# A change to a kernel

A Trainium2 kernel in Tile. Each change is traced through the code before it is run; then its result is given, and at the end why.

## The inputs

From the reference program:

~~~python
D_MODEL = 1024
BATCH = 1
SEQ = 1024
DEPTH = 1
DEC_BATCH = 8
DEC_SEQ = 8
PAST_LEN = 8192
PAGE_SIZE = 128
SGU_WIDTH = D_MODEL
SGU_GROUPS = 4
SGU_CHUNK = 128
MLSTM_WIDTH = D_MODEL
MLSTM_HEADS = 4
MLSTM_DK = MLSTM_WIDTH // MLSTM_HEADS
MLSTM_DV = MLSTM_WIDTH // MLSTM_HEADS
MLSTM_CHUNK = 128
POOL_WIDTH = D_MODEL
POOL_WINDOWS = (2, 4, 8, 16)
POOL_GROUPS = 4
POOL_BUF = 15
N_BRANCH = 3
EPS = 1e-6
IN_SIZES = (N_BRANCH * D_MODEL, SGU_WIDTH, SGU_WIDTH, SGU_WIDTH,
            MLSTM_WIDTH, MLSTM_WIDTH, MLSTM_WIDTH, MLSTM_WIDTH, MLSTM_WIDTH,
            MLSTM_HEADS, MLSTM_HEADS, POOL_WIDTH, POOL_WIDTH)
N_IN = sum(IN_SIZES)
kernel_name = "gated_sgu_mlstm_pool_decoder_step"
_first_inputs = setup_inputs
_narrow_inputs = setup_inputs
~~~

The reference program's inputs, by name, type and shape:

~~~text
x_prompt: float32 [1, 1024, 1024]
x_sample: float32 [8, 8, 1024]
c_prompt: float32 [1, 1024]
c_sample: float32 [8, 1024]
state_mlstm_C: float32 [1, 8, 4, 256, 256]
state_mlstm_n: float32 [1, 8, 4, 256]
state_mlstm_m: float32 [1, 8, 4]
state_pool: float32 [1, 8, 15, 1024]
w_mod: float32 [1, 1024, 3072]
b_mod: float32 [1, 3072]
norm_g: float32 [1, 1024]
w_in: float32 [1, 1024, 13320]
b_if: float32 [1, 8]
sgu_ln_g: float32 [1, 1024]
sgu_ln_b: float32 [1, 1024]
w_sgu: float32 [1, 4, 128, 128]
b_sgu: float32 [1, 4, 128]
mlstm_norm_g: float32 [1, 1024]
w_pool: float32 [1, 4, 256, 256]
pool_scale: float32 [1, 1024]
w_br_a: float32 [1, 1024, 1024]
w_br_b: float32 [1, 1024, 1024]
w_br_c: float32 [1, 1024, 1024]
w_out: float32 [1, 1024, 1024]
final_norm_g: float32 [1024]
~~~

## The kernel

This version passes the check below. Parts that the changes do not touch are left out, as marked.

~~~python
import numpy as np
import concourse.bacc as bacc
import concourse.bass as bass
import concourse.tile as tile
from concourse import mybir
from concourse.bass_utils import run_bass_kernel_spmd
F32 = mybir.dt.float32
F32R = mybir.dt.float32r
AF = mybir.ActivationFunctionType
ALU = mybir.AluOpType
PSUM = bass.MemoryType.PSUM
DRAM = bass.MemoryType.DRAM
D = 1024
TP = 1024
NB = 8
TS = 64
T = TP + TS
NH = 4
KT = 8
EPS = 1e-6
NEG = -1e30
GROUPS = ((0, 364), (364, 362), (726, 362))
# ... lines 23 to 25 left out
QK = 2
NQ = KT // QK
PW = 264
class Stream:
# ... lines 30 to 36 left out
    def add(self, src, cols=256):
# ... lines 38 to 42 left out
    def load(self):
        if self.nload >= len(self.loads):
            return
        ent = self.loads[self.nload]
        p, q, _ = ent
        t = self.kb.wraw.tile([128, QK, PW], F32, tag="raw", name=f"raw{self.nload}")
        self.kb.nc.sync.dma_start(t[:, :, : p["cols"]], p["src"][:, q * QK : (q + 1) * QK, :])
        ent[2] = t
        self.nload += 1
    def step(self):
        if self.nprep >= len(self.loads):
            return
        while self.nload < min(self.nprep + self.ahead, len(self.loads)):
            self.load()
        p, q, t = self.loads[self.nprep]
        kb = self.kb
        n = p["cols"]
        if p["hi"] is None:
            p["hi"] = kb.wsp.tile([128, KT, PW], F32R, tag="whi", name=f"whi{self.nprep}")
            p["lo"] = kb.wsp.tile([128, KT, PW], F32R, tag="wlo", name=f"wlo{self.nprep}")
        sl = slice(q * QK, (q + 1) * QK)
        hi = p["hi"][:, sl, :n]
        kb.A.copy(hi, t[:, :, :n])
        kb.V.tensor_tensor(out=p["lo"][:, sl, :n], in0=t[:, :, :n], in1=hi.bitcast(F32), op=ALU.subtract)
        p["done"] += 1
        self.loads[self.nprep][2] = None
        self.nprep += 1
        while self.nload < min(self.nprep + self.ahead, len(self.loads)):
            self.load()
    def need(self, p):
        while p["done"] < NQ:
            self.step()
# ... lines 75 to 77 left out
class Builder:
    def __init__(self, tc, ins, outs):
# ... lines 80 to 83 left out
        self.V = tc.nc.vector
        self.A = tc.nc.scalar
        self.G = tc.nc.gpsimd
        self.PE = tc.nc.tensor
# ... lines 88 to 90 left out
    def nm(self, s):
        self.uid += 1
        return f"{s}_{self.uid}"
    def slot(self, shape, dt=F32, name="s"):
        n = int(np.prod(shape[1:]))
        assert n <= SW, shape
        t = self.slots.tile([128, SW], dt, tag="s", name=self.nm(name))
        v = t[: shape[0], :n]
        if len(shape) == 3:
            v = v.rearrange("p (a b) -> p a b", b=shape[2])
        elif len(shape) == 4:
            v = v.rearrange("p (a b c) -> p a b c", b=shape[2], c=shape[3])
        return v
    def ps(self):
        return self.psum.tile([128, 512], F32, tag="ps", name=self.nm("ps"))
    def const(self, shape, name, dt=F32):
        return self.consts.tile(shape, dt, name=name)
    def cload(self, key, shape=None, src=None):
        src = self.i[key] if src is None else src
        t = self.const(list(shape or src.shape), "c_" + key)
        self.S.dma_start(t, src)
        return t
    def split(self, src, hi, lo):
        self.A.copy(hi, src)
        self.V.tensor_tensor(out=lo, in0=src, in1=hi.bitcast(F32), op=ALU.subtract)
# ... lines 116 to 120 left out
        self.G.tensor_tensor(out=y, in0=x, in1=self.mhalf[:p, :n], op=ALU.pow)
    def rsqrt_end(self, y, x, t):
        self.V.scalar_tensor_tensor(out=t, in0=y, scalar=-0.5, in1=x, op0=ALU.mult, op1=ALU.mult)
        self.V.tensor_tensor(out=t, in0=t, in1=y, op=ALU.mult)
        self.V.scalar_tensor_tensor(out=y, in0=t, scalar=1.5, in1=y, op0=ALU.add, op1=ALU.mult)
    def tick(self, n=1):
        for _ in range(n):
            while self.side:
# ... lines 129 to 131 left out
                except StopIteration:
                    self.side.pop(0)
            else:
                return
    def drain(self):
        while self.side:
            self.tick()
    def prep_some(self, panel, u, total):
        want = -(-NQ * (u + 2) // max(1, total - 1))
        nxt = self.st.queue.index(panel) + 1
        if nxt < len(self.st.queue):
            p = self.st.queue[nxt]
            while p["done"] < min(NQ, want):
                self.st.step()
    def b_panel(self, panel, acts, evac, nk=KT, kouter=False, hook=None):
        self.st.need(panel)
        hi, lo = panel["hi"], panel["lo"]
        units = [(f, g) for f in range(2) for g in range(3)]
        def mms(ps, f, g, k):
            g0, n = GROUPS[g]
            ah, al = acts[k]
            fs = slice(f * 128, f * 128 + 128)
            trip = ((hi, ah), (hi, al), (lo, ah))
            for j, (w, a) in enumerate(trip):
                self.PE.matmul(ps[:, :n], w[:, k, fs], a[:, g0 : g0 + n],
                               start=(k == 0 and j == 0), stop=(k == nk - 1 and j == 2))
        if kouter:
            pss = [self.ps() for _ in units]
            for k in range(nk):
                if hook is not None:
                    hook(k)
                for (f, g), p in zip(units, pss):
                    mms(p, f, g, k)
                self.prep_some(panel, k, nk)
            for (f, g), p in zip(units, pss):
                evac(f, g, p[:, : GROUPS[g][1]])
            return
        for u, (f, g) in enumerate(units):
            p = self.ps()
            for k in range(nk):
                mms(p, f, g, k)
            evac(f, g, p[:, : GROUPS[g][1]])
            self.prep_some(panel, u, len(units))
            self.tick()
    def a_panel(self, panel, acts, stack, evac, cols=256):
        self.st.need(panel)
        hi, lo = panel["hi"], panel["lo"]
        for t in range(9):
            p = self.ps()
            if t < 8:
                ts = slice(t * 128, t * 128 + 128)
                for k in range(KT):
                    ah, al = acts[k]
                    for j, (a, w) in enumerate(((ah, hi), (ah, lo), (al, hi))):
                        self.PE.matmul(p[:, :cols], a[:, ts], w[:, k, :cols],
                                       start=(k == 0 and j == 0), stop=(k == KT - 1 and j == 2))
                evac(t, p[:, :cols])
            else:
                for k in range(KT):
                    for j, w in enumerate((hi, lo)):
                        self.PE.matmul(p[:, :cols], stack[:, k, :], w[:, k, :cols],
                                       start=(k == 0 and j == 0), stop=(k == KT - 1 and j == 1))
                r = self.tmp.tile([64, PW], F32, tag="smp", name=self.nm("smp"), bufs=2)
                self.A.copy(r[:, :cols], p[64:128, :cols])
                self.V.tensor_tensor(out=r[:, :cols], in0=r[:, :cols], in1=p[0:64, :cols], op=ALU.add)
                evac(t, r[:, :cols])
            self.prep_some(panel, t, 9)
            self.tick()
    def build(self):
        tc = self.tc
        with (
            tc.tile_pool(name="consts", bufs=1) as self.consts,
            tc.tile_pool(name="wraw", bufs=5) as self.wraw,
            tc.tile_pool(name="wsp", bufs=2) as self.wsp,
            tc.tile_pool(name="tmp", bufs=3) as self.tmp,
            tc.tile_pool(name="slots", bufs=33) as self.slots,
            tc.tile_pool(name="psum", bufs=8, space=PSUM) as self.psum,
            tc.tile_pool(name="dram", bufs=1, space=DRAM) as self.dram,
# ... lines 210 to 214 left out
    def body(self):
        i = self.i
        self.st = st = Stream(self)
        pan = {}
        order = (["q"], ["va"], ["k"], ["v"], ["zb"], ["ob"])
        for (nm_,) in order:
            for n in range(4):
                g = nm_ == "zb" and n == 0
                src = i["w_zb0"] if g else i["w_in"][self.PANEL[nm_] + n]
                pan[nm_, n] = st.add(src, 264 if g else 256)
        for n in range(4):
            for nm_ in ("p", "zc"):
                pan[nm_, n] = st.add(i["w_in"][self.PANEL[nm_] + n])
        for n in range(4):
            for nm_ in ("u", "za"):
                pan[nm_, n] = st.add(i["w_in"][self.PANEL[nm_] + n])
        for n in range(12):
            pan["mg", n] = st.add(i["w_in"][self.PANEL["mg"] + n])
        for x in (2, 0, 1):
            for n in range(4):
                pan["br", x, n] = st.add(i["w_br"][x * 4 + n])
        for n in range(4):
            pan["out", n] = st.add(i["w_out"][n])
        self.pan = pan
        self.qd = self.dtile([8, 128, T], "qd")
# ... lines 240 to 244 left out
        self.yd = {x: [self.dtile([128, T], f"yd{x}_{f}") for f in range(8)] for x in (0, 2)}
# ... lines 246 to 253 left out
        self.merge_gates()
        self.finish()
    def start(self):
        i, V, A, G, PE, S = self.i, self.V, self.A, self.G, self.PE, self.S
        cT = self.cload("cT")
        raws, xs = {}, []
        def ssload(k):
            if k < KT:
                raws[k] = [self.slot([128, 4, 256], name="ss") for _ in range(2)]
                for j in range(2):
                    S.dma_start(raws[k][j], i["w_ms"][k, j])
        def xload():
            k = len(xs)
            x = self.slot([128, T], name="x")
# ... lines 268 to 291 stand in the diff
        self.mhalf = self.const([128, 16], "mhalf")
        G.memset(self.mhalf, -0.5)
        ones = self.const([128, 1], "ones")
        G.memset(ones, 1.0)
        self.scs = self.slot([128, KT, 64], F32R, name="scs")
        V.tensor_copy(self.scs, zero.unsqueeze(1).to_broadcast([128, KT, 64]))
        sc = self.const([128, KT, 9], "sc")
        A.activation(sc, cT, AF.Tanh, scale=0.5)
        V.scalar_tensor_tensor(out=sc, in0=sc, scalar=1.0, in1=cT, op0=ALU.add, op1=ALU.mult)
# ... lines 301 to 329 stand in the diff
                for j in range(2):
# ... lines 331 to 372 stand in the diff
            V.tensor_scalar(ms[:, :8], p[:, :8], 1.0 / D, EPS, ALU.mult, ALU.add)
            V.tensor_scalar(ms[:64, 8:9], p[:64, 8:9], 1.0 / D, EPS, ALU.mult, ALU.add)
            self.rsqrt(rs, ms, rt)
        def rms_rows():
            for b in range(3):
                p = self.ps()
                n = 0
                for t in range(4 * b, min(9, 4 * b + 4)):
                    m = 128 if t < 8 else 64
                    PE.matmul(p[:, n : n + m], rs[:m, t : t + 1].to_broadcast([m, 128]), self.ident[:m, :m],
# ... lines 383 to 477 stand in the diff
        def evac(f, g, ps):
            g0, w = GROUPS[g]
            if g == 0:
                st[f] = self.slot([128, T], name="row")
            if scale is None:
                self.A.copy(st[f][:, g0 : g0 + w], ps)
            else:
                self.A.mul(st[f][:, g0 : g0 + w], ps, scale)
            if g == 2:
                self.G.dma_start(dst[2 * n + f], st.pop(f))
        return evac
    def gen_gate(self):
        i, V, S, PE = self.i, self.V, self.S, self.PE
        row = self.slot([9, D], name="gate")
        bm = self.slot([9, D], name="bgate")
        S.dma_start(bm, i["bmodg"].partition_broadcast(9))
        yield
        for n in range(4):
            w = []
            for j in range(2):
                raw = self.slot([128, 4, 256], name="wg")
                S.dma_start(raw, i["w_mg"][n][:, j * 4 : j * 4 + 4, :])
                w.append([raw, self.slot([128, 4, 256], F32R, name="wgh"), self.slot([128, 4, 256], F32R, name="wgl")])
            yield
            for j in range(2):
                self.split(*w[j])
                yield
            p = self.ps()
            for k in range(KT):
                for j in (1, 2):
                    PE.matmul(p[:64, :256], self.scs[:, k, :], w[k // 4][j][:, k % 4, :],
                              start=(k == 0 and j == 1), stop=(k == KT - 1 and j == 2))
            r = row[:, n * 256 : n * 256 + 256]
            self.A.copy(r, p[32:41, :256])
            V.tensor_tensor(out=r, in0=r, in1=p[0:9, :256], op=ALU.add)
            V.tensor_tensor(out=r, in0=r, in1=bm[:, n * 256 : n * 256 + 256], op=ALU.add)
            yield
        V.tensor_scalar(row, row, 0.5, None, ALU.mult)
        self.G.dma_start(self.gated, row)
        yield
    def inputs_of_mixers(self):
        i, V, A, G, S = self.i, self.V, self.A, self.G, self.S
        sg = self.slot([128, 2, NH, 128], name="sgc")
        self.w_sguT, self.bsgu = sg[:, 0], sg[:, 1]
        S.dma_start(self.w_sguT, i["w_sguT"])
        self.w_sguS = self.cload("w_sguS")
        cm = self.slot([128, 128], name="keep")
        S.dma_start(cm, i["keep"])
        cms = self.slot([64, 64], name="keepS")
        S.dma_start(cms, i["keepS"])
        S.dma_start(self.bsgu, i["b_sgu"].partition_broadcast(128))
        self.maskp = self.cload("maskp")
        self.masks = self.cload("masks")
        self.bmask = self.cload("bmask")
        self.bif = self.cload("b_ifT")
        self.sm0 = self.cload("state_mT")
        self.n0 = self.cload("state_nT")
        self.ngc = self.cload("mnorm_gT")
# ... lines 536 to 542 stand in the diff
            V.tensor_tensor(out=self.w_sguS[:, g, :], in0=self.w_sguS[:, g, :], in1=cms, op=ALU.mult)
        V.tensor_scalar(self.bsgu, self.bsgu, 0.5, None, ALU.mult)
        V.tensor_scalar(self.ngc, self.ngc, 0.5, None, ALU.mult)
        V.tensor_scalar(self.psc, self.psc, 0.5, None, ALU.mult)
        self.va = [self.slot([128, D], name="va") for _ in range(9)]
        for n in range(4):
            def evac(t, src, n=n):
                m = src.shape[0]
                A.activation(self.va[t][:m, n * 256 : n * 256 + 256], src, AF.Gelu_apprx_tanh)
            self.a_panel(self.pan["va", n], self.h, self.hs, evac)
        self.drain()
        self.side = [self.gen_ln(), self.gen_sgu()]
        for n in range(4):
            self.b_panel(self.pan["k", n], self.h, self.evac_rows(n, self.kd, 0.0625))
        for n in range(4):
            self.a_panel(self.pan["v", n], self.h, self.hs, self.evac_tok(n, self.vd, "copy"))
        self.drain()
        self.gsb = self.const([128, 9, 8], "gsb")
        for n in range(4):
            if n == 1:
                self.side = [self.gen_gates()]
            self.a_panel(self.pan["zb", n], self.h, self.hs, self.evac_tok(n, self.zd, "silu"),
                         cols=264 if n == 0 else 256)
        for n in range(4):
            self.a_panel(self.pan["ob", n], self.h, self.hs, self.evac_tok(n, self.od, "tanh"))
        self.drain()
    def evac_tok(self, n, dst, kind):
        V, A = self.V, self.A
        st = {}
        def evac(t, src):
            m = src.shape[0]
            if t % 4 == 0:
                st[0] = self.slot([128, 4, 256], name="tok")
            out = st[0][:m, t % 4, :]
            v = src[:, :256]
            if kind == "copy":
                if m == 64:
                    V.tensor_copy(out, v)
                else:
                    A.copy(out, v)
            elif kind == "tanh":
                A.activation(out, v, AF.Tanh, scale=0.5)
            else:
                th = self.tmp.tile([128, 364], F32, tag="tt", name=self.nm("th"), bufs=4)
                A.activation(th[:m, :256], v, AF.Tanh, scale=0.5)
                V.scalar_tensor_tensor(out=out, in0=th[:m, :256], scalar=1.0, in1=v, op0=ALU.add, op1=ALU.mult)
                if src.shape[1] > 256:
                    A.copy(self.gsb[:m, t, :], src[:, 256:264])
            cs = slice(n * 256, n * 256 + 256)
            if t == 8:
                self.G.dma_start(dst[TP:T, cs], out)
            elif t % 4 == 3:
                r0 = (t - 3) * 128
                self.G.dma_start(dst[r0 : r0 + 512, cs].rearrange("(c p) f -> p c f", p=128), st[0])
        return evac
    def gen_ln(self):
        i, V, G, S = self.i, self.V, self.G, self.S
# ... lines 600 to 603 left out
        mv = self.const([128, 9, 2], "ln_mv")
        var = self.const([128, 9], "ln_var")
        rs = self.const([128, 9], "ln_rs")
        rt = self.const([128, 9], "ln_rt")
        V.memset(mv, 1.0)
        for t in range(9):
            m = 128 if t < 8 else 64
            b6 = self.tmp.tile([128, 2, 6], F32, tag="b6", name=self.nm("b6"))
# ... lines 612 to 618 left out
        for t in range(9):
            m = 128 if t < 8 else 64
            a = self.va[t][:m]
            V.tensor_scalar(a, a, mv[:m, t, 0:1], rs[:m, t : t + 1], ALU.subtract, ALU.mult)
# ... lines 623 to 627 left out
    def gen_sgu(self):
        V, G, PE = self.V, self.G, self.PE
        for f in range(8):
            g = f // 2
            fs = slice(f * 128, f * 128 + 128)
            s = self.slot([128, T], name="s")
            for b in range(3):
                p = self.ps()
                if b < 2:
                    for j in range(4):
                        PE.matmul(p[:, j * 128 : j * 128 + 128], self.va[b * 4 + j][:, fs], self.w_sguT[:, g, :],
                                  start=True, stop=True)
                    V.scalar_tensor_tensor(
                        out=s[:, b * 512 : b * 512 + 512].rearrange("p (c t) -> p c t", t=128),
                        in0=p.rearrange("p (c t) -> p c t", t=128), scalar=0.5,
                        in1=self.bsgu[:, g, :].unsqueeze(1).to_broadcast([128, 4, 128]), op0=ALU.mult, op1=ALU.add)
                else:
                    PE.matmul(p[:, :64], self.va[8][:64, fs], self.w_sguS[:, g, :], start=True, stop=True)
                    V.scalar_tensor_tensor(
                        out=s[:, TP:T].rearrange("p (c t) -> p c t", t=8),
                        in0=p[:, :64].rearrange("p (c t) -> p c t", t=8), scalar=0.5,
                        in1=self.bsgu[:, g, 0:8].unsqueeze(1).to_broadcast([128, 8, 8]), op0=ALU.mult, op1=ALU.add)
# ... lines 650 to 652 left out
    def gen_gates(self):
        i, V, A, G, PE, S = self.i, self.V, self.A, self.G, self.PE, self.S
        row = lambda nm_: self.slot([NH, T], name=nm_)
        kp, ng = row("kp"), row("ngr")
        S.dma_start(kp, i["rst"])
        S.dma_start(ng, i["rstneg"])
        ir, fr = row("ir"), row("fr")
        for which, dst in ((0, ir), (1, fr)):
            for b in range(3):
                p = self.ps()
                n = 0
                for t in range(b * 4, min(9, b * 4 + 4)):
                    m = 128 if t < 8 else 64
                    PE.transpose(p[:NH, n : n + m], self.gsb[:m, t, which * 4 : which * 4 + 4], self.ident[:m, :m])
# ... lines 667 to 669 left out
        ab = row("ab")
        V.scalar_tensor_tensor(out=ab, in0=fr, scalar=-1.0, in1=fr, op0=ALU.mult, op1=ALU.max)
        A.activation(ab, ab, AF.Exp, scale=-1.0)
        yield
        A.activation(ab, ab, AF.Ln, bias=1.0)
        V.scalar_tensor_tensor(out=fr, in0=fr, scalar=0.0, in1=ab, op0=ALU.min, op1=ALU.subtract)
# ... lines 676 to 679 left out
        V.tensor_tensor(out=ir, in0=ir, in1=b, op=ALU.subtract)
# ... lines 681 to 684 left out
        mc = self.const([NH, 17], "mc")
        mo = self.const([NH, 8], "mo")
        me = self.const([NH, 16], "me")
        dec = self.const([NH, 16], "dec")
        mns = self.const([NH, 8], "mns")
        V.memset(mc, 0.0)
        V.tensor_tensor_scan(mo, cm[:, 127:TP:128], b[:, 127:TP:128], 0.0, ALU.max, ALU.add)
# ... lines 692 to 695 left out
        parts = ((0, 8, 128, 0), (TP, 8, 8, 8))
# ... lines 697 to 699 left out
        def col(r, p):
            o, c, l, j = p
            return r[:, j : j + c].unsqueeze(2).to_broadcast([NH, c, l])
# ... lines 703 to 706 left out
        V.tensor_copy(me[:, 0:8], m[:, 127:TP:128])
        V.tensor_copy(me[:, 8:16], m[:, TP + 7 : T : 8])
        V.tensor_tensor(out=dec, in0=mc[:, :16], in1=me, op=ALU.subtract)
        A.activation(dec, dec, AF.Exp)
        G.dma_start(self.decd, dec)
        V.tensor_tensor(out=mns, in0=me[:, 8:16], in1=b[:, TP + 7 : T : 8], op=ALU.add)
# ... lines 713 to 715 left out
        for p in parts:
            V.tensor_tensor(out=view(wi, p), in0=col(mc, p), in1=view(m, p), op=ALU.subtract)
# ... lines 718 to 720 left out
        V.tensor_tensor(out=b, in0=b, in1=m, op=ALU.add)
        A.activation(b, b, AF.Exp, scale=-1.0)
# ... lines 723 to 729 left out
        for p in parts:
            V.tensor_tensor(out=view(we, p), in0=view(ir, p), in1=col(me, p), op=ALU.subtract)
        A.activation(we, we, AF.Exp)
        yield
        self.cols = self.const([128, 3, 9, NH], "cols")
        pc = self.ps()
        for q, r in enumerate((ir, b, we)):
# ... lines 737 to 742 left out
        pv = pc[:, :108].rearrange("p (q t h) -> p q t h", t=9, h=NH)
# ... lines 744 to 749 left out
    def pool_branch(self):
        i, V, A, G, S = self.i, self.V, self.A, self.G, self.S
        npp = self.const([128, 8, PB], "npp")
        nps = self.slot([128, 8, 8, PB], name="nps")
        for g in range(4):
# ... lines 755 to 760 left out
            def evac_p(f, gr, ps, g=g, pbs=pbs, pss=pss):
                g0, n = GROUPS[gr]
# ... lines 763 to 775 left out
            def gen_pool(g=g, w=w, pbs=pbs, pss=pss, gates=gates, wsl=wsl):
                pooled = {}
                for f in range(2):
                    pb, sb = pbs[f], pss[f]
                    cur, cs = pb, sb
                    bufs = [self.slot([128, 16 + TP], name="pa") for _ in range(2 if w > 2 else 1)]
# ... lines 782 to 805 left out
                    hi = self.slot([128, T], F32R, name="phi")
                    lo = self.slot([128, T], F32R, name="plo")
# ... lines 808 to 810 left out
                for f in range(2):
                    for gr in range(3):
                        g0, n = GROUPS[gr]
                        p = self.ps()
                        fs = slice(f * 128, f * 128 + 128)
                        for k in range(2):
                            ah, al = pooled[k]
# ... lines 818 to 830 left out
            def evac_z(f, gr, ps, g=g, gates=gates):
                g0, n = GROUPS[gr]
# ... lines 833 to 838 left out
    def merge_gates(self):
        V, A, G, S = self.V, self.A, self.G, self.S
        self.side += [self.gen_prompt(), self.gen_sample()]
        for n in range(4):
# ... lines 843 to 845 left out
            def evac_u(f, g, ps):
                g0, w = GROUPS[g]
# ... lines 848 to 851 left out
            def evac_za(f, g, ps, n=n):
                g0, w = GROUPS[g]
# ... lines 854 to 863 left out
        for n in range(12):
            st = {}
            def evac(f, g, ps, n=n):
                g0, w = GROUPS[g]
# ... lines 868 to 881 left out
        for _ in range(3):
            self.prep_tile(x)
    def prep_tile(self, x):
# ... lines 885 to 887 left out
        raw = self.slot([128, T], name="yraw")
        self.S.dma_start(raw, self.ybd[k] if x == 1 else self.yd[x][k])
        hi = self.slot([128, T], F32R, name="yhi")
        lo = self.slot([128, T], F32R, name="ylo")
        self.split(raw, hi, lo)
        self.acts[x].append((hi, lo))
    def free_and_prep(self, cur, x):
        def hook(k):
            if k > 1:
                self.prep_tile(x)
        return hook
    def lstm_tail(self, c, m, t1, st6, den, zb):
        V, G = self.V, self.G
        sm = self.tmp.tile([128, 8, NH], F32, tag="lsm", name=self.nm("lsm"), bufs=2)
# ... lines 902 to 905 left out
        V.tensor_tensor(out=r, in0=den[:m], in1=self.cols[:m, 1, c, :], op=ALU.max)
        V.reciprocal(r, r)
        V.tensor_tensor(out=v, in0=r, in1=r, op=ALU.mult)
        V.tensor_tensor(out=v, in0=v, in1=mv[:m, :, 1], op=ALU.mult)
        V.tensor_scalar(v, v, EPS, None, ALU.add)
        self.rsqrt(rs, v, rt)
        V.tensor_tensor(out=rs, in0=rs, in1=r, op=ALU.mult)
# ... lines 913 to 915 left out
        V.tensor_tensor(out=t1[:m], in0=t1[:m], in1=zb[:m], op=ALU.mult)
        yield
    def lstm_out(self, m, t1, t0):
        V, G, PE = self.V, self.G, self.PE
        tf = t1.rearrange("p h e -> p (h e)")
        yb = self.slot([128, 8, 128], name="yb")
        for j in range(2):
            p = self.ps()
            pv = p.rearrange("p (f t) -> p f t", t=128)
# ... lines 925 to 930 left out
    def weights_rows(self, c, m, t0, mask):
        rb = self.slot([128, 2, NH, m], name="rb")
# ... lines 933 to 935 left out
    def gen_prompt(self):
        V, A, G, PE, S = self.V, self.A, self.G, self.PE, self.S
# ... lines 938 to 953 left out
        nxt = loads(0)
        yield
        for c in range(8):
            q, k, rb = nxt
# ... lines 958 to 983 left out
            if c < 7:
                nxt = loads(c + 1)
# ... lines 986 to 1027 left out
    def gen_sample(self):
        i, V, A, G, PE, S = self.i, self.V, self.A, self.G, self.PE, self.S
# ... lines 1030 to 1033 left out
        rb = self.weights_rows(c, m, t0, self.masks)
# ... lines 1035 to 1039 left out
        V.tensor_tensor(out=rb[:m, 0], in0=rb[:m, 0], in1=self.masks.unsqueeze(1).to_broadcast([m, NH, m]), op=ALU.add)
# ... lines 1041 to 1051 left out
        V.tensor_tensor(out=E[:, 1], in0=p[:m, : NH * m].rearrange("p (h t) -> p h t", t=m), in1=E[:, 0], op=ALU.mult)
# ... lines 1053 to 1089 left out
        den = self.tmp.tile([128, NH], F32, tag="den", name=self.nm("den"), bufs=2)
        no = self.const([128, NH, 8, 2], "no")
        qz = [self.slot([128, SW], F32R, name="qz") for _ in range(2)]
        for d in range(2):
            G.tensor_copy(qz[d].rearrange("p (a b) -> p a b", b=64), self.zero.unsqueeze(1).to_broadcast([128, 17, 64]))
        yield
        pair, spl, kms, pns = {}, {}, {}, {}
        def load(n):
            if n >= 16:
                return
            h, b2 = divmod(n, 4)
            Ct = pair[n] = self.slot([128, 2, 2, 258], name="C0")
            for b in range(2):
                S.dma_start(Ct[:, b, :, 0:256], i["state_C"][2 * b2 + b, h].rearrange("(d p) e -> p d e", p=128))
            G.tensor_copy(Ct[:, :, :, 256], self.n0[:, h, 2 * b2 : 2 * b2 + 2, :])
            G.memset(Ct[:, :, :, 257:258], 0.0)
        def head(h):
# ... lines 1107 to 1113 left out
            km = kms[h] = [self.slot([96, 4, 256], F32R, name="km") for _ in range(2)]
            for b in range(8):
                V.tensor_scalar(km[b // 4][:, b % 4, :], kst[b // 4][:, h, :].bitcast(F32), self.bmask[:, b % 4 : b % 4 + 1], None, ALU.mult)
        def parts(x):
# ... lines 1118 to 1120 left out
            self.split(pair[x // 2][:, x % 2], Cs[:, 0], Cs[:, 1])
        def finish_head(h):
            pn = pns.pop(h)
            r = t1[:, h, :]
            V.tensor_tensor(out=r, in0=r, in1=pn[0:64, :258], op=ALU.add)
            u = self.tmp.tile([64, PW], F32, tag="smp", name=self.nm("smp"), bufs=2)
            A.copy(u[:, :258], pn[64:128, :258])
            V.tensor_tensor(out=r, in0=r, in1=u[:, :258], op=ALU.add)
            A.activation(den[:m, h : h + 1], t1[:, h, 256:257], AF.Abs, scale=2.0)
        load(0)
        load(1)
# ... lines 1132 to 1135 left out
        for x in range(32):
            h, bb = divmod(x, 8)
            Ct, Cs = pair[x // 2][:, bb % 2], spl.pop(x)
            if bb == 0:
                pns[h] = self.ps()
            for d in range(2):
                for j in range(2):
                    PE.matmul(pns[h][:, :258], qz[d][:, bb * 128 : bb * 128 + 128], Cs[:, j, d, :],
                              start=(bb == 0 and d == 0 and j == 0), stop=(bb == 7 and d == 1 and j == 1))
            pu = []
            for d in range(2):
                p = self.ps()
                PE.matmul(p[:, :258], kms[h][bb // 4][:, bb % 4, d * 128 : d * 128 + 128], vst[bb // 4][:, h, :],
                          start=True, stop=True)
                pu.append(p)
# ... lines 1151 to 1155 left out
            if bb % 2:
                G.tensor_copy(no[:, h, bb - 1 : bb + 1, :], pair.pop(x // 2)[:, :, :, 256])
                load(x // 2 + 2)
            if bb == 7:
                kms.pop(h)
# ... lines 1161 to 1177 left out
    def finish(self):
        i, V, A, G, S = self.i, self.V, self.A, self.G, self.S
# ... lines 1180 to 1183 left out
        for xi, x in enumerate((2, 0, 1)):
            if x == 1:
                self.drain()
            for n in range(4):
                mg = {}
                def evac(f, g, ps, x=x, xi=xi, n=n):
                    g0, w = GROUPS[g]
# ... lines 1191 to 1196 left out
                    m = mg[f][:, g0 : g0 + w]
                    d = merged[ft][:, g0 : g0 + w]
# ... lines 1199 to 1203 left out
                    if xi == 2 and g == 2:
                        hi = self.slot([128, T], F32R, name="mhi")
                        lo = self.slot([128, T], F32R, name="mlo")
                        self.split(merged.pop(ft), hi, lo)
                        mh[ft] = (hi, lo)
                acts = self.acts[x]
                if n < 3 or xi == 2:
                    self.b_panel(self.pan["br", x, n], acts, evac)
                else:
                    y = (2, 0, 1)[xi + 1]
                    if y == 1:
                        self.drain()
                    self.prep_y(y)
                    self.b_panel(self.pan["br", x, n], acts, evac, kouter=True, hook=self.free_and_prep(acts, y))
                    while len(self.acts[y]) < KT:
# ... lines 1219 to 1221 left out
        acts = [mh[k] for k in range(KT)]
        mstack = self.slot([128, KT, 128], F32R, name="mstack")
        for k in range(KT):
            A.copy(mstack[:, k, 0:64], acts[k][0][:, TP:].bitcast(F32))
            A.copy(mstack[:, k, 64:128], acts[k][1][:, TP:].bitcast(F32))
# ... lines 1227 to 1234 left out
        for t in range(9):
# ... lines 1236 to 1238 left out
            xo.append(r)
        ssq = self.const([128, 9, 4], "ssq")
        fin = self.const([128, 9, 4], "fin")
        def final(t, stage):
# ... lines 1243 to 1248 left out
            elif stage == 1:
# ... lines 1250 to 1253 left out
        for n in range(4):
            cs = slice(n * 256, n * 256 + 256)
            def evac(t, src, n=n, cs=cs):
                m = src.shape[0]
                gt = gp if t < 8 else gs
                tt = self.tmp.tile([128, 364], F32, tag="tt", name=self.nm("tt"), bufs=4)
                V.tensor_tensor(out=tt[:m, :256], in0=gt[:m, cs], in1=src, op=ALU.mult)
                V.tensor_tensor(out=xo[t][:m, cs], in0=xo[t][:m, cs], in1=tt[:m, :256], op=ALU.add)
                t2 = self.tmp.tile([128, 364], F32, tag="tt", name=self.nm("tt"), bufs=4)
                A.activation(t2[:m, :256], xo[t][:m, cs], AF.Square, accum_out=ssq[:m, t, n : n + 1])
                if n == 3:
                    for stage in (2, 1, 0):
                        if 0 <= t - stage:
                            final(t - stage, stage)
            self.a_panel(self.pan["out", n], acts, mstack, evac)
        final(7, 2)
        final(8, 1)
        final(8, 2)
_BLOCKS = (("mg", 0, 12), ("u", 3072, 4), ("va", 4096, 4), ("za", 5120, 4), ("q", 6144, 4), ("k", 7168, 4),
           ("v", 8192, 4), ("ob", 9216, 4), ("zb", 10240, 4), ("p", 11272, 4), ("zc", 12296, 4))
_PANEL = {}
_n = 0
for _name, _c0, _cnt in _BLOCKS:
# ... lines 1277 to 1282 stand in the diff
    L = {}
    tok = np.concatenate([a["x_prompt"][0], a["x_sample"].reshape(TS, D)], 0)
    L["x_tok"] = tok
    L["xT"] = tok.T.reshape(8, 128, T)
    c = np.concatenate([a["c_prompt"], a["c_sample"]], 0)
    L["cT"] = c.T.reshape(8, 128, 9).transpose(1, 0, 2)
    wm = a["w_mod"][0]
    L["w_ms"] = wm[:, :2048].reshape(2, 4, 128, 2, 8, 128).transpose(4, 0, 2, 1, 3, 5).reshape(8, 2, 128, 4, 256)
    sel = np.zeros((64, 9), f)
    sel[np.arange(9), np.arange(9)] = 1.0
    sel[32 + np.arange(9), np.arange(9)] = 1.0
    L["sel"] = sel
    def panels(w):
        n = w.shape[1] // 256
# ... lines 1297 to 1304 left out
    L["w_in"] = panels(np.concatenate([wi[:, c0 : c0 + 256 * n] for _, c0, n in _BLOCKS], 1))
# ... lines 1306 to 1338 left out
    first[0:TP:128] = True
    first[TP::8] = True
# ... lines 1341 to 1347 left out
def kernel(**inputs):
# ... lines 1349 to 1354 left out
    for n, (k, s) in enumerate(_OUTS.items()):
        outs[k] = nc.dram_tensor(f"out_{n}_dram", s, F32, kind="ExternalOutput").ap()
    with tile.TileContext(nc) as tc:
        Builder(tc, ins, outs).build()
    r = run_bass_kernel_spmd(nc, [arrays], core_ids=[0])
    g = {k: np.asarray(r.results[0][f"out_{n}_dram"]) for n, k in enumerate(_OUTS)}
    return (
        g["y"][:TP].reshape(1, TP, D),
        g["y"][TP:].reshape(NB, 8, D),
# ... lines 1364 to 1373 left out
~~~

## The check

Each version is built for the chip and then run in the instruction-level simulator with its race detector on. The run must end, and the outputs must be finite and agree with the reference within bounds. A version can fail by a data race, a semaphore race, a deadlock, NaN or inf, wrong values, a read of memory that it has not written, or a refusal by the build. The simulator fills memory that was never written with NaN and refuses most reads of bytes that still belong to an earlier tile. Tile gives a tile its slot at its first write; tiles of one tag take their slots in the order in which the code first writes them, while other ready work may be reordered; a deadlock over slots is found when the kernel is built. The race detector takes semaphore waits and drains, with what follows from them, as order. Queue order serves between TensorE's matmuls and transposes, except in the row-tile case below; on another engine it does not order a compute instruction's write after an earlier compute instruction's read, whatever the distance. It also counts as data races, when nothing orders them, two engines on one PSUM bank and 32-partition quadrant, reads included; two matmuls from different row tiles of one tiling mode into one bank and quadrant; and two Pool instructions in which different Q7 cores both read or both write the same 16 partitions, the cores being counted from each operand's start partition. A wait on an engine's compute instruction covers its earlier compute instructions. Most reads of SBUF or PSUM bytes last written under another tensor's name are refused, padding included.

## Change 1, to the kernel above

~~~diff
--- before.py
+++ after.py
@@ -268,24 +268,18 @@
             S.dma_start(x, i["xT"][k])
             xs.append(x)
         ssload(0)
-        xload()
+        sel = self.cload("sel")
         bmod = self.cload("bmodT")
         ng = self.cload("norm_gT")
-        sel = self.cload("sel")
-        self.st.load()
-        ssload(1)
-        xload()
-        xload()
-        self.st.load()
-        ssload(2)
-        xload()
-        xload()
-        self.st.load()
-        ssload(3)
-        xload()
-        xload()
-        self.st.load()
-        xload()
+        nss = 1
+        for what in self.ORDER_DMA:
+            if what == "m":
+                ssload(nss)
+                nss += 1
+            elif what == "x":
+                xload()
+            else:
+                self.st.load()
         self.ident = self.cload("ident")
         zero = self.zero = self.const([128, 64], "zero")
         G.memset(zero, 0.0)
@@ -301,29 +295,23 @@
         V.tensor_scalar(sc, sc, 0.5, None, ALU.mult)
         A.copy(self.scs[:, :, 0:9], sc)
         V.tensor_tensor(out=self.scs[:, :, 32:41], in0=sc, in1=self.scs[:, :, 0:9].bitcast(F32), op=ALU.subtract)
-        V.tensor_scalar(bmod[:, 1, :], bmod[:, 1, :], 1.0, None, ALU.add)
         am = self.const([128, KT, 9], "am")
         sm = self.const([128, KT, 9], "sm")
-        wsp, pmod, xsp = {}, {}, {}
-        acc = self.slot([128, T], name="acc")
-        panel = self.pan["q", 0]
+        xsp, xas = [], {}
+        sqs = []
         smp = slice(TP, T)
         bview = lambda ap: ap.rearrange("p (b j) -> p b j", j=8)
         bcol = lambda ap: ap.unsqueeze(2).to_broadcast([128, 8, 8])
+        wsp, pmod = {}, {}
         def split_mod(k):
-            if k >= KT:
-                return
-            raw = raws.pop(k)
             wsp[k] = []
             for j in range(2):
                 hi = self.slot([128, 4, 256], F32R, name="ssh")
                 lo = self.slot([128, 4, 256], F32R, name="ssl")
-                self.split(raw[j], hi, lo)
+                self.split(raws[k][j], hi, lo)
                 wsp[k].append((hi, lo))
-            ssload(k + 4)
+            raws.pop(k)
         def mul_mod(k):
-            if k >= KT:
-                return
             p = pmod[k] = self.ps()
             w = wsp.pop(k)
             for kk in range(KT):
@@ -331,42 +319,44 @@
                     PE.matmul(p[:64, :256], self.scs[:, kk, :], w[kk // 4][j][:, kk % 4, :],
                               start=(kk == 0 and j == 0), stop=(kk == KT - 1 and j == 1))
         def copy_mod(k):
-            if k < KT:
-                t = self.tmp.tile([64, PW], F32, tag="smp", name=self.nm("smp"), bufs=2)
-                A.copy(t[:, :256], pmod[k][:64, :256])
-                pmod[k] = t
+            t = self.tmp.tile([64, PW], F32, tag="smp", name=self.nm("smp"), bufs=2)
+            A.copy(t[:, :256], pmod[k][:64, :256])
+            pmod[k] = t
         def turn_mod(k):
-            if k >= KT:
-                return
             t = pmod.pop(k)
             p = self.ps()
             for j in range(2):
                 PE.matmul(p[:, j * 16 : j * 16 + 9], t[:, j * 128 : j * 128 + 128], sel, start=True, stop=True)
             V.tensor_scalar(sm[:, k, :], p[:, 0:9], bmod[:, 0, k : k + 1], None, ALU.add)
             V.tensor_scalar(am[:, k, :], p[:, 16:25], bmod[:, 1, k : k + 1], ng[:, k : k + 1], ALU.add, ALU.mult)
+        def scale_x(k):
             x = xs[k]
-            V.tensor_scalar(x[:, :TP], x[:, :TP], am[:, k, 0:1], None, ALU.mult)
-            V.tensor_tensor(out=bview(x[:, smp]), in0=bview(x[:, smp]), in1=bcol(am[:, k, 1:9]), op=ALU.mult)
+            xa = xas[k] = self.slot([128, T], name="xa")
+            V.tensor_scalar(xa[:, :TP], x[:, :TP], am[:, k, 0:1], None, ALU.mult)
+            V.tensor_tensor(out=bview(xa[:, smp]), in0=bview(x[:, smp]), in1=bcol(am[:, k, 1:9]), op=ALU.mult)
             hi = self.slot([128, T], F32R, name="xhi")
             lo = self.slot([128, T], F32R, name="xlo")
-            self.split(x, hi, lo)
-            xsp[k] = (hi, lo)
+            xsp.append((hi, lo))
+            A.copy(hi, xa)
+        def low_x(k):
+            V.tensor_tensor(out=xsp[k][1], in0=xas[k], in1=xsp[k][0].bitcast(F32), op=ALU.subtract)
         def square(k):
-            if k >= KT:
-                return
+            x = xs[k]
+            xs[k] = None
+            sq = self.slot([128, T], name="sq") if k else None
             if k == 0:
-                A.activation(acc, xs[0], AF.Square)
+                sqs.append(self.slot([128, T], name="acc"))
+                A.activation(sqs[0], x, AF.Square)
             else:
-                sq = self.slot([128, T], name="sq")
-                A.activation(sq, xs[k], AF.Square)
-                G.tensor_tensor(out=acc, in0=acc, in1=sq, op=ALU.add)
+                A.activation(sq, x, AF.Square)
+                G.tensor_tensor(out=sqs[0], in0=sqs[0], in1=sq, op=ALU.add)
         rs = self.const([128, 9], "rs")
         rb = self.slot([128, T], name="rb")
         def rms_sum():
             p = self.ps()
             for t in range(9):
                 m = 128 if t < 8 else 64
-                PE.matmul(p[:m, t : t + 1], acc[:, t * 128 : t * 128 + m], ones, start=True, stop=True)
+                PE.matmul(p[:m, t : t + 1], sqs[0][:, t * 128 : t * 128 + m], ones, start=True, stop=True)
             ms = self.const([128, 9], "ms")
             rt = self.const([128, 9], "rt")
             V.memset(ms, 1.0)
@@ -383,95 +373,138 @@
                               start=True, stop=True)
                     n += m
                 A.copy(rb[:, b * 512 : b * 512 + n], p[:, :n])
-        square(0)
-        split_mod(0)
-        mul_mod(0)
-        square(1)
-        split_mod(1)
-        copy_mod(0)
-        turn_mod(0)
-        mul_mod(1)
-        square(2)
-        split_mod(2)
-        sums = [self.ps() for _ in range(6)]
-        self.st.need(panel)
-        hi, lo = panel["hi"], panel["lo"]
-        def mms(k, us):
-            for u in us:
-                f, (g0, n) = u // 3, GROUPS[u % 3]
-                fs = slice(f * 128, f * 128 + 128)
-                ah, al = xsp[k]
-                for j, (w, a) in enumerate(((hi, ah), (hi, al), (lo, ah))):
-                    PE.matmul(sums[u][:, :n], w[:, k, fs], a[:, g0 : g0 + n],
-                              start=(k == 0 and j == 0), stop=(k == KT - 1 and j == 2))
-        for k in range(KT):
-            copy_mod(k + 1)
-            mms(k, range(0, 3))
-            turn_mod(k + 1)
-            mms(k, range(3, 6))
-            xsp.pop(k)
-            mul_mod(k + 2)
-            split_mod(k + 3)
-            if k == 0:
-                square(3)
-                square(4)
-            if k == 1:
-                square(5)
-                square(6)
-                square(7)
-            if k == 4:
-                rms_sum()
-            if k == 5:
-                rms_rows()
-        ssp = self.const([128, KT, 2, 10], "ssp", F32R)
-        V.tensor_copy(ssp.rearrange("p k j b -> p k (j b)"), zero[:, 0:20].unsqueeze(1).to_broadcast([128, KT, 20]))
-        self.split(sm, ssp[:, :, 0, 0:9], ssp[:, :, 1, 0:9])
-        p = self.ps()
-        for f in range(2):
-            for k in range(KT):
-                for j, w in enumerate((hi, lo)):
-                    PE.matmul(p[:, f * 32 : f * 32 + 20], w[:, k, f * 128 : f * 128 + 128],
-                              ssp[:, k].rearrange("p j b -> p (j b)"),
-                              start=(k == 0 and j == 0), stop=(k == KT - 1 and j == 1))
-        sw = self.const([128, 2, 9], "sw")
-        sl = self.const([128, 2, 9], "sl")
-        pv = p[:, 0:64].rearrange("p (f x) -> p f x", x=32)
-        A.copy(sl, pv[:, :, 10:19])
-        V.tensor_tensor(out=sw, in0=sl, in1=pv[:, :, 0:9], op=ALU.add)
-        rows = [self.slot([128, T], name="row") for _ in range(2)]
-        for u in range(6):
-            f, (g0, n) = u // 3, GROUPS[u % 3]
-            r = rows[f][:, g0 : g0 + n]
-            V.tensor_tensor(out=r, in0=rb[:, g0 : g0 + n], in1=sums[u][:, :n], op=ALU.mult)
-            e = min(TP, g0 + n)
-            A.activation(rows[f][:, g0:e], rows[f][:, g0:e], AF.Identity, bias=sw[:, f, 0:1])
-            if u % 3 == 2:
-                V.tensor_tensor(out=bview(rows[f][:, smp]), in0=bview(rows[f][:, smp]), in1=bcol(sw[:, f, 1:9]), op=ALU.add)
-                G.dma_start(self.qd[f], rows[f])
+        def mms(w, sums, k):
+            ah, al = xsp[k]
+            for part in (0, 1):
+                for u in range(6):
+                    f, (g0, n) = u // 3, GROUPS[u % 3]
+                    fs = slice(f * 128, f * 128 + 128)
+                    for j, (ww, a) in enumerate(((1, al),) if part else ((1, ah), (0, ah))):
+                        PE.matmul(sums[u][:, :n], w["hi" if ww else "lo"][:, k, fs], a[:, g0 : g0 + n],
+                                  start=(k == 0 and part == 0 and j == 0), stop=(k == KT - 1 and part == 1))
         self.h = []
         self.hs = self.slot([128, KT, 128], F32R, name="hstack")
+        def h_scale(k):
+            if k < KT:
+                x = xas[k]
+                (V, G)[k % 2].tensor_tensor(out=x, in0=x, in1=rb, op=ALU.mult)
         def make_h(k):
-            x = xs[k]
-            xs[k] = None
-            V.tensor_tensor(out=x, in0=x, in1=rb, op=ALU.mult)
+            if k >= KT:
+                return
+            x = xas.pop(k)
             V.tensor_tensor(out=bview(x[:, smp]), in0=bview(x[:, smp]), in1=bcol(sm[:, k, 1:9]), op=ALU.add)
             hh = self.slot([128, T], F32R, name="hhi")
             hl = self.slot([128, T], F32R, name="hlo")
             A.activation(hh[:, :TP], x[:, :TP], AF.Identity, bias=sm[:, k, 0:1])
             A.copy(hh[:, smp], x[:, smp])
+            h_scale(k + 2)
             V.scalar_tensor_tensor(out=hl[:, :TP], in0=x[:, :TP], scalar=sm[:, k, 0:1], in1=hh[:, :TP].bitcast(F32),
                                    op0=ALU.add, op1=ALU.subtract)
             V.tensor_tensor(out=hl[:, smp], in0=x[:, smp], in1=hh[:, smp].bitcast(F32), op=ALU.subtract)
             G.tensor_copy(self.hs[:, k, 0:64], hh[:, smp].bitcast(F32))
             G.tensor_copy(self.hs[:, k, 64:128], hl[:, smp].bitcast(F32))
             self.h.append((hh, hl))
-        def hook(k):
-            if k == 0:
-                make_h(0)
-            if k + 1 < KT:
-                make_h(k + 1)
-        self.st.need(self.pan["q", 1])
-        self.b_panel(self.pan["q", 1], self.h, self.evac_rows(1, self.qd), kouter=True, hook=hook)
+        def shift_mm(w):
+            p = self.ps()
+            for k in range(KT):
+                for j in ("hi", "lo"):
+                    PE.matmul(p[:64, :256], self.scs2[:, k, :], w[j][:, k, :256],
+                              start=(k == 0 and j == "hi"), stop=(k == KT - 1 and j == "lo"))
+            t = self.tmp.tile([64, PW], F32, tag="smp", name=self.nm("smp"), bufs=2)
+            A.copy(t[:, :256], p[:64, :256])
+            return t
+        def shift_turn(t):
+            p = self.ps()
+            for j in range(2):
+                PE.matmul(p[:, j * 16 : j * 16 + 9], t[:, j * 128 : j * 128 + 128], sel, start=True, stop=True)
+            sw = self.tmp.tile([128, 2, 9], F32, tag="sw", name=self.nm("sw"), bufs=2)
+            V.tensor_copy(sw, p[:, 0:32].rearrange("p (f x) -> p f x", x=16)[:, :, 0:9])
+            return sw
+        def raw_rows(sums):
+            rows = [self.slot([128, T], name="row") for _ in range(2)]
+            for u in range(6):
+                f, (g0, n) = u // 3, GROUPS[u % 3]
+                if u % 2:
+                    V.tensor_copy(rows[f][:, g0 : g0 + n], sums[u][:, :n])
+                else:
+                    A.copy(rows[f][:, g0 : g0 + n], sums[u][:, :n])
+            return rows
+        def finish_rows(n, rows, sw, f):
+            r = rows[f]
+            G.tensor_tensor(out=r, in0=r, in1=rb, op=ALU.mult)
+            A.activation(r[:, :TP], r[:, :TP], AF.Identity, bias=sw[:, f, 0:1])
+            V.tensor_tensor(out=bview(r[:, smp]), in0=bview(r[:, smp]), in1=bcol(sw[:, f, 1:9]), op=ALU.add)
+            G.dma_start(self.qd[2 * n + f], r)
+        w0, w1 = self.pan["q", 0], self.pan["q", 1]
+        sums = [self.ps() for _ in range(6)]
+        seq = self.ORDER_PE
+        nxt = {"m": 0, "x": 0}
+        todo = list(seq)
+        ready = []
+        def prepare():
+            if not todo:
+                return
+            what = todo.pop(0)
+            k = nxt[what]
+            nxt[what] += 1
+            if what == "m":
+                split_mod(k)
+            else:
+                scale_x(k)
+            ready.append((what, k))
+        prepare()
+        prepare()
+        V.tensor_scalar(bmod[:, 1, :], bmod[:, 1, :], 1.0, None, ALU.add)
+        turned = 0
+        while ready:
+            what, k = ready.pop(0)
+            if what == "m":
+                mul_mod(k)
+                copy_mod(k)
+                if k:
+                    turn_mod(k - 1)
+                    turned = k
+                prepare()
+            else:
+                low_x(k)
+                if turned == KT - 1:
+                    turn_mod(KT - 1)
+                    turned = KT
+                prepare()
+                square(k)
+                self.st.step()
+                mms(w0, sums, k)
+        self.scs2 = self.slot([128, KT, 64], F32R, name="scs2")
+        V.tensor_copy(self.scs2, zero.unsqueeze(1).to_broadcast([128, KT, 64]))
+        A.copy(self.scs2[:, :, 0:9], sm)
+        V.tensor_tensor(out=self.scs2[:, :, 32:41], in0=sm, in1=self.scs2[:, :, 0:9].bitcast(F32), op=ALU.subtract)
+        rows = raw_rows(sums)
+        sums = [self.ps() for _ in range(6)]
+        sw = []
+        for k in range(KT):
+            mms(w1, sums, k)
+            if k == 1:
+                t = shift_mm(w0)
+            if k == 2:
+                sw.append(shift_turn(t))
+                rms_sum()
+            if k == 3:
+                rms_rows()
+            if k > 3:
+                self.st.step()
+        t = shift_mm(w1)
+        sw.append(shift_turn(t))
+        for f in range(2):
+            finish_rows(0, rows, sw[0], f)
+        rows = raw_rows(sums)
+        for f in range(2):
+            finish_rows(1, rows, sw[1], f)
+        h_scale(0)
+        h_scale(1)
+        for k in range(KT):
+            xsp[k] = None
+            make_h(k)
+        self.b_panel(self.pan["q", 2], self.h, self.evac_rows(2, self.qd))
         self.side = [self.gen_gate()]
     def evac_rows(self, n, dst, scale=None):
         st = {}
@@ -536,7 +569,7 @@
         self.psc = self.cload("pool_scaleT")
         self.invc = self.const([128, NH, 16], "invc")
         S.dma_start(self.invc, i["invcnt"].partition_broadcast(128))
-        for n in range(2, 4):
+        for n in range(3, 4):
             self.b_panel(self.pan["q", n], self.h, self.evac_rows(n, self.qd))
         for g in range(NH):
             V.tensor_tensor(out=self.w_sguT[:, g, :], in0=self.w_sguT[:, g, :], in1=cm, op=ALU.mult)
@@ -1277,6 +1310,8 @@
     _PANEL[_name] = _n
     _n += _cnt
 Builder.PANEL = _PANEL
+Builder.ORDER_DMA = "mmmmmmwxmxwxxwxxwxx"
+Builder.ORDER_PE = "mmmmmmmxmxxxxxxx"
 def _layout(x):
     a = {k: np.asarray(v) for k, v in x.items()}
     f = np.float32
~~~

### Trace

1. The hunks, in order.
 - Front DMAs: `ORDER_DMA` drives `ssload`, `xload` and `self.st.load()`. Tag "s" slots and tag "raw" are touched.
 - Modulation: guards go, `split_mod` no longer calls `ssload(k + 4)`, and new slots `xa`, `xhi`, `xlo`, `acc`, `sq` appear. `ssp` goes.
 - Projections: q panels 0 and 1 both accumulate in six `sums` banks. `scs2`, `shift_mm`, `shift_turn` (tmp tag "sw", bufs 2), `raw_rows`, `finish_rows` and `h_scale` are added.
 - End of `start`: `b_panel` on q 2 runs there, before `self.side = [self.gen_gate()]`.
 - `inputs_of_mixers`: `range(2, 4)` becomes `range(3, 4)`.
 - Two order strings are added.

2. Order strings. "mmmmmmwxmxwxxwxxwxx" holds 7 m, 8 x and 4 w. With `ssload(0)` that makes ss 0..7, x 0..7 and four raw loads. "mmmmmmmxmxxxxxxx" holds 8 m and 8 x. No index runs over.

3. Is `am` ready for each `scale_x(k)`? x0 is prepared while m5 is processed, after `turn_mod(4)`. x1 is prepared while x0 is processed (turned = 6), and x2 while m7 is processed, after `turn_mod(6)`. The pop of x1 finds `turned == KT - 1` and runs `turn_mod(7)`. x7 is prepared at the pop of x6. Closed by `if turned == KT - 1`.

4. Slots in `start`, with 33 available. The front takes 16 ss + 8 x + scs = 25. `split_mod(0)` takes 4, giving 29, and releases 2, giving 27. `split_mod(1)` reaches 31, then 29. `mul_mod(0)` releases 4, giving 25; each later m peaks at 29 or less. After the last x: 8 xa + 16 xhi/xlo + acc + scs = 26. scs2 makes 27 and two rows 29; rb comes after acc is gone. Then xhi/xlo leave in the second loop, before hhi/hlo arrive. This part fits.

5. PSUM, 8 banks. Six `sums` plus `mul_mod` and `turn_mod` results make 8. In the second loop the earlier sums are read by `raw_rows` before the new ones start; `shift_mm`, `shift_turn`, `rms_sum` and the three `rms_rows` tiles rotate through two banks. Each `sums[u]` starts once, at k = 0, part 0, j = 0, and receives hi·ah, lo·ah, hi·al. Two starts in one `shift_turn` bank only clear bits, as the Trainium skill's PSUM page states, and nothing accumulates over them.

6. Weight panels, tags "whi"/"wlo" with bufs 2. The x loop makes 8 steps: q0 gets 4, q1 gets 4. `mms(w0, sums, k)` needs quarter k // 2 and k + 1 steps are done. Steps at k = 4..7 write q2 into q0's slot, whose last reader is `shift_mm(w0)` at k = 1. q3 follows `shift_mm(w1)`. No cycle.

7. Values and unwritten bytes. `scs2` is zeroed over all 64 columns, then 0:9 and 32:41 are filled; `sel` adds both halves. `shift_turn` reads columns 0:9 and 16:25, both written. `square(k)` reads the unscaled x, since scaling now goes to `xa`. `xa` is written over 0:1024 and 1024:1088. Rows 0..3 of `qd` come from `finish_rows`, 4..5 from q 2, 6..7 from q 3. Clean. All new Pool operands are SBUF.

8. `b_panel` on q 2 calls `self.tick()` before `side` is assigned in `start`. Its first value is in left-out lines of `__init__`, so nothing is concluded.

9. The tick schedule has changed. Previously q 2 and q 3 both ran with `gen_gate` on `side`: 12 ticks. Now only q 3 does: 6 ticks. How does the rest of `gen_gate` meet the slots of `self.va`? The yields are: one after `bm`; then per n one after the raw loads, one after each of two splits, one after the matmuls; then a last one. The middle of `tick` is left out; its printed form, with `except StopIteration` popping, is taken as one yield per tick.

10. Ticks by hand. In q 3: tick 1 bm; 2 raws n0; 3 and 4 splits; 5 matmuls n0; 6 raws n1. In va panel 0, each tick follows `evac(t, ...)`: t0 split, t1 split, t2 matmuls n1, t3 raws n2, t4 and t5 splits, t6 matmuls n2, t7 raws n3 (tick 14), t8 first split of n3 (tick 15).

11. Live "s" slots at that t8 tick:
 - `self.h`: 8 pairs, 16, read by later va, k and v panels.
 - `self.hs`: 1, giving 17.
 - `self.scs`: 1, needed by the n3 matmuls, 18.
 - `sg` (`w_sguT`, `bsgu`): 1, needed by `gen_sgu`, 19.
 - `row` and `bm`: 2, both used for n3, 21.
 - `self.va[0..8]`: 9, each first written in this panel at its t and read until `gen_sgu`, 30.
 - the two n3 `raw` tiles: 2, 32.
 `keep` and `keepS` are finished before va; q rows leave by DMA.

12. The split is `self.A.copy(hi, src)`, then the subtract into `lo` with `in0=src`. `hi` takes slot 33. `lo` needs a 34th. raw j = 0 can be released only after that very subtract; raw j = 1 only after its own later split. `row`, `bm` and `scs` wait for the n3 matmuls, which need `lo`. h and va wait for later panels and generators. The pool is `bufs=33`.

13. Does the old order avoid this? Its 12 ticks end after both n2 splits. In va panel 0, t0 gives the n2 matmuls, t1 raws n3, t2 and t3 splits, t4 matmuls. At the second n3 split va holds 4: 21 + 4 + 6 = 31. So the passing kernel stays under 33, and the lost six ticks bring the excess. Reordering ready work cannot help, since slots of one tag are taken in written order and every holder waits on something behind `lo`.

14. Weighing: `start` itself, its banks, panels and arithmetic close. The fault is the slot cycle at tick 15 in the first va panel, 34 slots wanted from 33, on every schedule. Its remaining uncertainty is the left-out tick body. Forecast: a deadlock over "s" slots, found at build.

Verdict before the run: it deadlocks (chance of passing: 8 in 100).

### Result

The version deadlocked.

~~~text
DeadlockException: Deadlock detected!
Tile raw29_1928 (needed by I-1929, InstDMACopy from kernel.py::49) is waiting for a slot of tag 'raw' of pool 'wraw' (bufs=5); all of that tag's slots are held by raw24_1583, raw25_1615, raw26_1693, raw27_1759, raw28_1896.
Tile wgl_222_1838 (needed by I-1865, InstTensorTensor from kernel.py::115) is waiting for a slot of tag 's' of pool 'slots' (bufs=33); all of that tag's slots are held by bgate_175_1350, gate_174_1349, hhi_145_1030, hhi_147_1040, hhi_149_1050, hhi_151_1060, hhi_153_1070, hhi_155_1080, hhi_157_1090, hhi_159_1099, hlo_146_1031, hlo_148_1041, hlo_150_1051, hlo_152_1061, hlo_154_1071, hlo_156_1081, hlo_158_1091, hlo_160_1100, hstack_27_218, scs_25_206, sgc_169_1285, va_195_1544, va_196_1545, va_197_1546, va_198_1547, va_199_1548, va_200_1549, va_201_1550, va_202_1551, va_203_1552, wg_220_1835, wg_ [cut]
If the tiles on a line above must be live at the same time, raise bufs= for their tag or give some of them another tag.
  line 1392, in kernel: with tile.TileContext(nc) as tc:
~~~

## Trying a fix

Steps 9 to 13 found it: `wgl_222_1838` is step 12's 34th tile, with `va_195_1544` to `va_203_1552` already holding nine; the holder list is cut after `wg_220_1835`. The repair gives `gen_gate` its six lost ticks, by starting it before q 2.

~~~diff
--- before.py
+++ after.py
@@ -505,6 +505,6 @@
             xsp[k] = None
             make_h(k)
+        self.side = [self.gen_gate()]
         self.b_panel(self.pan["q", 2], self.h, self.evac_rows(2, self.qd))
-        self.side = [self.gen_gate()]
     def evac_rows(self, n, dst, scale=None):
         st = {}
~~~

With 12 ticks before va panel 0, the second n3 split meets four `va` tiles: 21 + 4 + 6 = 31 of 33. During q 2 the count is h 16, `hs`, `scs`, gate and bias 2, weights 6, rows 2: 28, since scaled inputs and `rb` have had their last use. What remains is a fault in the simulator run that the build stop hid, or a left-out line of `tick`; neither shows in the printed code. Chance of passing: 85 in 100.

The patched version passed the check.

The passing run confirms that starting `gen_gate` before q 2 removes the slot cycle and that it hid no other fault the check finds; it was not run on a chip. The patch cures the fault: it moves one line and writes no wait of its own. It gives up only q 2 free of gate work, as the change had it. Raising `bufs=33` is another possible repair. The space for more slots is not shown.

## Why change 1 failed

The message reports that all slots of tag "s" are held while `wgl_222_1838` waits for one. Steps 11 and 12 supply the rest: none of the holders' last uses can come before the write that waits. The wait for `raw29` is likely a consequence.

Before the change the generator was protected by its 12 ticks, spread over q 2 and q 3, which put the n = 3 splits early in the va panel.

The trace in hindsight. Right cause. Steps 10 to 12 decided it, and the run of the patched version bears out step 13: with 12 ticks back, the build and the simulator run both pass.

Step 3 is false at "x7 is prepared at the pop of x6". Each pop prepares the entry two further on; x7 is entry 15 of `ORDER_PE`, counted from 0, so it is prepared at the pop of x5, entry 13. `turn_mod(7)` has run by then, so the closure holds. Step 1 is false where it calls `xhi`, `xlo`, `acc` and `sq` new slots: the kernel before the change takes all four, and of those named only `xa` is new. The count in step 4 does not rest on this.

Step 9 took the left-out body of `tick` as one yield per tick; the deadlock at the predicted split fits that. Step 8's doubt on the first value of `self.side` raised no error, as the build got past it. The clean findings of steps 5 and 7 on accumulation, values and unwritten bytes were untested in the failing version, since no program ran; the patched version keeps those lines and passed.

To carry over. When a change moves a panel across the line that starts a side generator, recount the ticks left before the next long-lived group of tiles is written. Then add up the slots of the shared tag at the generator's widest point, including the output tile that must coexist with its source.
